# A change to a kernel

A Trainium2 kernel in raw Bass. Each change is traced through the code before it is run; then its result is given, and at the end why.

## The inputs

From the reference program:

~~~python
D_MODEL = 1024
BATCH = 1
SEQ = 256
DEPTH = 4
N_MIXERS = 3
D_FF = 2816
NORM_EPS = 1e-6
N_SUBLAYER_NORMS = 6
SWA_HEADS = 16
SWA_KV_HEADS = 4
SWA_GROUP = SWA_HEADS // SWA_KV_HEADS
SWA_HEAD_DIM = 64
SWA_WINDOW = 128
SWA_BLOCK = 128
GLA_HEADS = 4
GLA_DK = D_MODEL // 2
GLA_DV = D_MODEL
GLA_DK_HEAD = GLA_DK // GLA_HEADS
GLA_DV_HEAD = GLA_DV // GLA_HEADS
GLA_GATE_RANK = 16
GLA_GATE_TEMP = 16.0
GLA_CHUNK = 64
GLA_NORM_EPS = 1e-5
RWKV_HEAD_SIZE = 64
RWKV_HEADS = D_MODEL // RWKV_HEAD_SIZE
RWKV_DECAY_LORA = 64
RWKV_AAA_LORA = 64
RWKV_GATE_LORA = 160
RWKV_LNX_EPS = 64e-5
RWKV_N_SHIFT = 6
N_SWA_LAYERS = (DEPTH + 2) // 3
N_GLA_LAYERS = (DEPTH + 1) // 3
N_RWKV_LAYERS = DEPTH // 3
_first_inputs = first_inputs
_narrow_inputs = first_inputs
DEPTH_2 = 2
GRID_W = 64
CTX_LEN = 256
N_MIXERS_2 = 4
QBLOCK = 128
ROPE_BASE = 10000.0
LN_EPS = 1e-5
RMS_EPS = 1e-6
NEG_INF = -1e30
DEEPNORM_ALPHA = (2.0 * DEPTH_2) ** 0.25
DEEPNORM_BETA = (8.0 * DEPTH_2) ** -0.25
def setup_inputs(seed=0):
    out = dict(first_inputs(seed))
    for name, value in second_inputs(seed + 1).items():
        if name != "x":
            out[name + "_2"] = value
    return out
def setup_inputs(seed=0):
    import zlib
    import numpy as np
    out = dict(_drawn_inputs(seed))
    spreads = {}
    factors = {'ctx_2': 5.071,
     'ada_b_2': 8.0,
     'ffn_conv_b_2': 37.92,
     'mla_w_in_2': 4.305,
     'mla_q_norm_2': 8.0,
     'mla_kv_norm_2': 8.0,
     'mla_w_qb_2': 7.373,
     'mla_w_kvb_2': 4.338,
     'mla_w_o_2': 4.186,
     'na_rpb_2': 64.0}
    for name, (base, spread) in spreads.items():
        noise = np.random.default_rng([zlib.crc32(name.encode()), seed]).standard_normal(out[name].shape)
        drawn = base * np.exp(spread * noise) if base else spread * noise
        out[name] = jnp.asarray(drawn.astype(out[name].dtype))
    for name, factor in factors.items():
        out[name] = (out[name] * factor).astype(out[name].dtype)
    return out
~~~

## The kernel

This version passes the check below. Parts that the changes do not touch are left out, as marked.

~~~python
from contextlib import ExitStack
import concourse.bass as bass
from concourse import mybir
# ... lines 4 to 16 stand in the diff
EXPM = 0.6065306597126334
ENGINES = ("pe", "act", "dve", "pool")
MULT, ADD, SUB, MAXOP, MINOP, POW = ALU.mult, ALU.add, ALU.subtract, ALU.max, ALU.min, ALU.pow
CONSTS = [("ident", 128), ("swamask", 256), ("namask", 256), ("lev", 7 * 128), ("lev0t", 128),
# ... lines 21 to 23 left out
NCONST = 0
for _name, _n in CONSTS:
    CAT[_name] = (NCONST, _n)
    NCONST += _n
# ... lines 28 to 35 stand in the diff
        self.pre = []
        return (self.sem, self.n)
    def quiet(self, fn, *after):
        self.items.append((self.pre + list(after), fn, None, 0))
        self.pre = []
    def dma(self, fn, sem, *after):
        self.items.append((self.pre + list(after), fn, sem, 16))
        self.pre = []
    def last(self):
        return (self.sem, self.n)
    def emit(self, eng):
# ... lines 47 to 62 left out
        for after, fn, sem, by in self.items:
# ... lines 64 to 67 left out
class Chunk:
    def __init__(self, buf, sem, prev):
        self.buf, self.sem, self.prev = buf, sem, prev
        self.ready = None
        self.free = None
        self.held = False
class Ring:
    def __init__(self, q, bufs, sems):
        self.q, self.bufs, self.sems = q, bufs, sems
        self.cur = [None] * len(bufs)
        self.count = [0] * len(bufs)
        self.i = 0
# ... lines 80 to 88 left out
    def load(self, *parts):
        c = self.take()
        for n, (view, src) in enumerate(parts):
            self.count[c.slot] += 16
            self.q.dma(lambda e, d=view(c.buf), s=src: e.dma_start(d, s), c.sem, c.prev if n == 0 else None)
        c.ready = (c.sem, self.count[c.slot])
        return c
    def borrow(self):
        c = self.take()
        c.held = True
        return c
class Bank:
    def __init__(self, ap):
        self.ap, self.free = ap, None
class Rot:
    def __init__(self, things):
        self.things, self.i = things, 0
    def next(self):
        x = self.things[self.i % len(self.things)]
        self.i += 1
        return x
class Buf:
    def __init__(self, ap):
        self.ap, self.free = ap, None
# ... lines 113 to 116 left out
def mm(K, out, lhsT, rhs, start, stop, *after):
    K.pe.quiet(lambda e: e.matmul(out, lhsT, rhs, start=start, stop=stop), *after)
def mml(K, out, lhsT, rhs, start, stop, *after):
    return K.pe.do(lambda e: e.matmul(out, lhsT, rhs, start=start, stop=stop), *after)
def group(K, out, pairs, *after):
    n = len(pairs)
    t = None
    for i, (l, r) in enumerate(pairs):
        f = mml if i == n - 1 else mm
        t = f(K, out, l, r, i == 0, i == n - 1, *(after if i == 0 else ()))
    return t
# ... lines 128 to 131 left out
def act(K, out, in_, func, *after, scale=1.0, bias=0.0, accum=None):
    return K.act.do(lambda e: e.activation(out, in_, func, bias=bias, scale=scale, accum_out=accum), *after)
def tt(K, out, a, b, op, *after, q=None):
    return (q or K.dve).do(lambda e: e.tensor_tensor(out, a, b, op), *after)
# ... lines 136 to 139 left out
def stt(K, out, a, s, b, op0, op1, *after):
    return K.dve.do(lambda e: e.scalar_tensor_tensor(out=out, in0=a, scalar=s, in1=b, op0=op0, op1=op1), *after)
def red(K, out, a, op, *after):
    return K.dve.do(lambda e: e.tensor_reduce(out, a, AX.X, op), *after)
def cp(K, out, a, *after):
    return K.dve.do(lambda e: e.tensor_copy(out, a), *after)
def acp(K, out, a, *after):
    return act(K, out, a, ACT.Copy, *after)
def recip(K, out, a, *after):
    return K.dve.do(lambda e: e.reciprocal(out, a), *after)
def barrier(K):
    marks = [K.q[n].last() for n in ENGINES if K.q[n].n]
    for n in ENGINES:
# ... lines 153 to 165 stand in the diff
    a = K.smallbuf[:, K.stop:K.stop + n]
    K.stop += n
    return a
def v3(ap, b):
    return ap.rearrange("p (a b) -> p a b", b=b)
def row(K, src, n):
    return K.rows.load((lambda b: b[:, 0:n], src.partition_broadcast(128)))
def rowv(ap2, i):
    return ap2[i]
def bank2(K, i):
    return K.ps[:, i:i + 2, :].rearrange("p a b -> p (a b)")
# ... lines 177 to 181 left out
def rms_in(K, gcol, eps=1e-6):
    xt = K.xt3(T)
    rot = Rot(K.banks[0:4])
    done = []
    for t in range(2):
        ss, rs = small(K, 1), small(K, 1)
# ... lines 188 to 190 left out
        for half in range(2):
# ... lines 192 to 200 left out
def turn(K, src, dst, t, rot, *after):
    done = []
    for half in range(2):
        b = rot.next()
        for i in range(4):
            f = 4 * half + i
            tk = tpose(K, b.ap[:, i * 128:(i + 1) * 128], src[:, f * 128:(f + 1) * 128], i == 3,
                       list(after) if i == 0 else None, b.free if i == 0 else None)
        o = dst[:, 4 * half:4 * half + 4, t * 128:(t + 1) * 128]
        b.free = acp(K, o, v3(b.ap, 128), tk) if half else cp(K, o, v3(b.ap, 128), tk)
        done.append(b.free)
    return done
def post(K, t, src, grow, coef, *after):
    ss, rs = small(K, 1), small(K, 1)
    a = act(K, K.junk, src, ACT.Square, *after, accum=ss)
    a = rms_cols(K, rs, ss, D, 1e-6, coef, a)
# ... lines 217 to 223 stand in the diff
    return c
def projA(K, w, c0, ncols, x, ntok, rot, evac, *after, kt=8):
    i = 0
    step = min(ncols, SLOT // kt // 128 * 128)
    for c in range(0, ncols, step):
        n = min(step, ncols - c)
        ch = wA(K, w, c0 + c, n, kt)
        for j in range(0, n, 128):
            m = min(128, n - j)
            b = rot.next()
            tk = group(K, b.ap[0:m, 0:ntok], [(ch.v[:, k, j:j + m], x[:, k, 0:ntok]) for k in range(kt)],
# ... lines 235 to 237 left out
        ch.free = tk
def projB(K, w, c0, ncols, x, tiles, bankof, evac, *after, kt=8):
    for i, c in enumerate(range(0, ncols, 512)):
# ... lines 241 to 243 left out
        for k0 in range(0, kt, per):
            kn = min(per, kt - k0)
            ch = K.w.load((lambda b, kn=kn, n=n: v3(b[:, 0:kn * n], n),
# ... lines 247 to 249 left out
        for t in tiles:
            b = bankof(t, i)
            tk = None
            for k0, kn, ch in chs:
                for k in range(kn):
                    kk = k0 + k
                    first, last = kk == 0, kk == kt - 1
                    f = mml if last else mm
                    tk = f(K, b.ap[:, 0:n], x[:, kk, t * 128:(t + 1) * 128], ch.v[:, k, :], first, last,
                           ch.ready if k == 0 else None, b.free if first else None, list(after) if first else None)
            b.free = evac(t, i, b, tk)
        for k0, kn, ch in chs:
            ch.free = tk
def out_proj(K, w, x, tiles, *after):
    done = {}
    def bankof(t, i):
        return K.banks[2 * (t if len(tiles) > 2 else t + 2) + i]
    def evac(t, i, b, tk):
        done.setdefault(t, []).append(tk)
# ... lines 269 to 319 stand in the diff
    PT = Rot([Buf(arena(K, 512)) for _ in range(3)])
    SB = Rot([Buf(arena(K, 512)) for _ in range(2)]) if any(u["mask"] is not None for j in jobs for u in j["units"]) else None
    TB = Rot(K.banks[3:6])
    OB = Rot(K.banks[6:8])
    units = []
    for j in jobs:
        j["den"] = small(K, 8)
        j["nm"] = small(K, 8)
        for u in j["units"]:
            u["job"] = j
            u["last"] = u is j["units"][-1]
# ... lines 331 to 335 left out
    def soft(u):
# ... lines 337 to 339 left out
        src, t, scale = b.ap, u["ts"], u["scale"]
        if u["mask"] is not None:
            sb = SB.next()
            t = stt(K, v3(sb.ap, Kn), v3(b.ap, Kn), scale, bc(u["mask"], 1, [128, G, Kn]), MULT, ADD, t, sb.free)
            b.free = t
            src, scale = sb.ap, 1.0
# ... lines 346 to 351 left out
        for g in range(G):
            te = act(K, p.ap[:, g * Kn:(g + 1) * Kn], src[:, g * Kn:(g + 1) * Kn], ACT.Exp, t, p.free,
                     scale=scale, bias=nm[:, g:g + 1], accum=j["den"][:, s0 + g:s0 + g + 1])
# ... lines 355 to 370 left out
        b.free = u["tp"]
    def values(u):
# ... lines 373 to 383 left out
        if u["last"]:
            den = j["den"]
# ... lines 386 to 409 left out
def heads_out(K, dst, bank, den, after):
    return tt(K, v3(dst, 64), v3(bank, 64), bc(den, 2, [128, 8, 64]), MULT, after)
def swa(K, layer, j):
    barrier(K)
    w, bq = K.I["swa_w_qkv"][j], K.I["swa_b_qkv"][j]
    xt = K.xt3(T)
    xd = rms_in(K, K.col("norm_g", layer * 48 + 16, 8))
    QT, KT, V = v3(arena(K, 2048), T), v3(arena(K, 1024), T), v3(arena(K, 512), 256)
    O = v3(arena(K, 2048), D)
    brow = row(K, bq[1280:1536], 256)
    sink = row(K, K.I["swa_sinks"][j], 16)
    rot = Rot(K.banks[0:6])
    qd, kd, vd = [], [], []
# ... lines 423 to 427 left out
    for g0 in (0, 2):
        ch = K.w.load(*[(lambda b, n=n: v3(b, 256)[:, :, n * 64:(n + 1) * 64],
# ... lines 430 to 438 left out
        ch.free = tk
# ... lines 440 to 444 left out
    brow.free = vd[-1]
    ready = [qd[-1], kd[-1], vd[-1]]
    odone = {0: [], 1: []}
# ... lines 448 to 451 left out
    sink.free = skd
# ... lines 453 to 455 left out
        for half in range(2):
# ... lines 457 to 479 left out
    rot = Rot(K.banks[0:4])
# ... lines 481 to 483 left out
    grow = row(K, K.I["norm_g"][layer, 3], D)
    for t in range(2):
        y, tk = ys[t]
        bo.free = tt(K, O[:, t, :], y, bo.buf, ADD, tk, bo.ready, td[t])
        post(K, t, O[:, t, :], grow, 1.0, bo.free)
def gla(K, layer):
    barrier(K)
    w = K.I["gla_w_in"][0]
    xt = K.xt3(T)
    xd = rms_in(K, K.col("norm_g", layer * 48 + 16, 8))
    QT, KT, BT, E = [v3(arena(K, 1024), T) for _ in range(4)]
    V, GO = v3(arena(K, 2048), D), v3(arena(K, 2048), D)
# ... lines 496 to 498 left out
    rot = Rot(K.banks)
    ch = wA(K, w, 3072, 16)
    wg = K.w.load((lambda b: b[0:16, 0:512], K.I["gla_w_gate2"][0]))
    bg = row(K, K.I["gla_b_gate"][0], 512)
    b = rot.next()
    tk = group(K, b.ap[0:16, 0:T], [(ch.v[:, k, :], xt[:, k, :]) for k in range(8)], ch.ready, b.free, xd)
    ch.free = tk
    b.free = tg = acp(K, GL[0:16, :], b.ap[0:16, 0:T], tk)
# ... lines 507 to 510 left out
        tk = mml(K, b.ap, GL[0:16, t * 128:(t + 1) * 128], wg.buf[0:16, 0:512], True, True, tg, wg.ready, b.free)
        z, la = Z[:, t, :], LA[:, t, :]
        b.free = a = tt(K, z, b.ap, bg.buf[:, 0:512], ADD, tk, bg.ready)
# ... lines 514 to 518 left out
    wg.free = tk
    bg.free = a
# ... lines 521 to 526 left out
        tk = mml(K, b.ap[:, 128:256], LA[:, 1, hs], K.c("incl"), False, True)
        b.free = cp(K, BT[:, h, :], b.ap[:, 0:T], tk)
        bd.append(b.free)
    qk = []
    def evqk(i, b, tk):
        r = act(K, QT[:, i, :] if i < 4 else KT[:, i - 4, :], b.ap[:, 0:T], ACT.Copy, tk,
                scale=128.0 ** -0.5 if i < 4 else 1.0)
# ... lines 534 to 536 left out
    vd, gd = [], []
# ... lines 538 to 551 left out
        zd.append(K.pool.do(lambda e, x=x: e.memset(x, 0.0), bd))
    tmp = K.junk[:, 0:512]
# ... lines 554 to 561 left out
        b.free = pd[t] = tt(K, PP[t], v3(b.ap, 128), bc(K.c("ident"), 1, [128, 4, 128]), MULT, tk)
    efree = None
    tfree = None
    for l in range(8):
# ... lines 566 to 569 left out
        a1 = tt(K, two["e"][:, :, 1, :], two["b"][:, :, 1, :], ref, SUB, bd, efree)
# ... lines 571 to 594 left out
    O = v3(E.rearrange("p h t -> p (h t)"), 256)
    O2 = v3(BT.rearrange("p h t -> p (h t)"), 256)
    od = []
    for t in range(2):
# ... lines 599 to 608 left out
        ss, rs = small(K, 4), small(K, 4)
# ... lines 610 to 615 left out
        ng.free = a
        a = tt(K, dst, dst, v3(GO[:, t, :], 256), MULT, a, gd[-1])
        od.append(a)
    rot = Rot(K.banks[0:4])
    td = [turn(K, (O if t == 0 else O2).rearrange("p a b -> p (a b)"), xt, t, rot, od, gd[-1]) for t in range(2)]
    ys = out_proj(K, K.I["gla_w_o"][0], xt, (0, 1), td)
    grow = row(K, K.I["norm_g"][layer, 3], D)
    for t in range(2):
        post(K, t, ys[t][0], grow, 1.0, ys[t][1])
def every_other(ap, n):
    return ap.rearrange("p (m two d) -> p two m d", two=2, d=64)[:, n]
# ... lines 627 to 643 stand in the diff
    HW, HA, HG = K.tmp[:, 0, 0:256], K.tmp[:, 0, 256:512], v3(K.tmp[:, 0, 512:1024], 256)
    rot = Rot(K.banks)
    d = tt(K, xx[:, :, 1:T], x[:, :, 0:T - 1], x[:, :, 1:T], SUB, xd)
    d = ts(K, xx[:, :, 0:1], x[:, :, 0:1], -1.0, MULT, d)
    mfree = [None, None]
    def mix(i, which):
        m = (M0, M1)[which]
        for k in range(8):
            r = stt(K, m[:, k, :], xx[:, k, :], K.col("rwkv_mu", i * 8 + k, 1), x[:, k, :], MULT, ADD, d,
                    mfree[which])
        return m, r
    def lora(i, which, wname, n, outs, func):
        m, r = mix(i, which)
        ch = wA(K, I[wname][0], 0, n)
# ... lines 658 to 665 left out
        ch.free = tk
# ... lines 667 to 675 left out
        for half in range(2):
# ... lines 677 to 683 left out
        tk = mml(K, b.ap[:, 0:T], w2.buf[0:64, 1024 + k * 128:1024 + (k + 1) * 128], HA[0:64, :], True, True,
                 t_ha, b.free)
        b.free = t_a = act(K, AT[:, k, :], b.ap[:, 0:T], ACT.Sigmoid, tk, bias=K.col("rwkv_a0", k, 1))
    w2.free = tk
    g2 = K.w.load((lambda b: b[:, 0:1024], I["rwkv_g2"][0][0:128, :]),
                  (lambda b: b[0:32, 1024:2048], I["rwkv_g2"][0][128:160, :]))
    gd = []
    for t in range(2):
        for half in range(2):
# ... lines 693 to 698 left out
    g2.free = tk
# ... lines 700 to 721 left out
    rot = Rot(K.banks[0:7])
# ... lines 723 to 727 left out
        tk = mml(K, b.ap[:, 0:T], K.c("blk"), sq[:, k, :], True, True, a, b.free)
        rn = M1[:, k, :]
        a = ts(K, rn, b.ap[:, 0:T], 1e-24, MAXOP, tk)
        b.free = a
# ... lines 732 to 743 left out
    bb.free = bd
    E = Rot([Buf(M0[:, 2 * i:2 * i + 2, :].rearrange("p a b -> p (a b)")) for i in range(4)])
    HT = Rot([Buf(M1[:, i, :]) for i in range(8)])
    tod = []
    hatd = {}
    for k in range(8):
        for t in range(2):
# ... lines 751 to 771 left out
            else:
# ... lines 773 to 779 left out
                acp(K, KTO[:, k * 128:(k + 1) * 128], bt.ap[:, 0:128], tk)
                bt.free = acp(K, BTO[:, k * 128:(k + 1) * 128], bt.ap[:, 128:256])
                tod.append(bt.free)
            tt(K, RT[:, k, s], RT[:, k, s], eb.ap[:, 0:128], MULT, o1)
            tt(K, KT[:, k, s], KT[:, k, s], e.ap[:, 0:128], MULT)
            tt(K, BT[:, k, s], BT[:, k, s], e.ap[:, 0:128], MULT)
            o2 = tt(K, KK[:, k, s], KK[:, k, s], e.ap[:, 128:256], MULT)
# ... lines 787 to 796 stand in the diff
    ident4 = bc(K.c("ident"), 1, [128, 4, 128])
    strict4, incl4 = bc(K.c("strict"), 1, [128, 4, 128]), bc(K.c("incl"), 1, [128, 4, 128])
    lev4 = [bc(K.c("lev")[:, l * 128:(l + 1) * 128], 1, [128, 4, 128]) for l in range(7)]
    lev0t = bc(K.c("lev0t"), 1, [128, 4, 128])
    rot = Rot(K.banks)
    sd = {}
    yd = {0: [], 1: []}
    prevu = [mixed, K.dve.last(), K.act.last()]
    for t in range(2):
        for hh in range(2):
            s = slice(t * 128, (t + 1) * 128)
# ... lines 808 to 903 left out
    lg, lb = row(K, I["rwkv_lnx_g"][0], D), row(K, I["rwkv_lnx_b"][0], D)
    od = []
    for t in range(2):
        y3 = v3(Y[:, t, :], 64)
        mu, ss, rs = small(K, 16), small(K, 16), small(K, 16)
        tmp = K.tmp[:, t, :]
# ... lines 910 to 917 left out
        lg.free = a
        a = tt(K, Y[:, t, :], Y[:, t, :], lb.buf, ADD, a, lb.ready)
        lb.free = a
# ... lines 921 to 924 left out
        c.free = [od[-1], K.pe.last()]
        c.held = False
    ot = v3(K.xtbuf[:, 2048:4096], T)
    rot = Rot(K.banks[0:4])
    td = [turn(K, Y[:, t, :], ot, t, rot, od[t]) for t in range(2)]
    ys = out_proj(K, I["rwkv_w_o"][0], ot, (0, 1), td)
    grow = row(K, I["norm_g"][layer, 3], D)
    for t in range(2):
        post(K, t, ys[t][0], grow, 1.0, ys[t][1])
def ada(K):
# ... lines 935 to 939 left out
    for i in range(2):
        b = K.banks[i]
        w = K.I["ada_w_2"][i]
        for c in range(24):
            ch = wA(K, w, c * 256, 256)
            for s in range(2):
                f = 2 * c + s
                tk = group(K, b.ap[:, 2 * f:2 * f + 2],
                           [(ch.v[:, k, s * 128:(s + 1) * 128], s3[:, k, :]) for k in range(8)], ch.ready, a, b.free)
            ch.free = tk
        m = K.mod[i]
        r = tt(K, m, b.ap[:, 0:96].rearrange("p (f two) -> p f two", two=2),
# ... lines 952 to 960 stand in the diff
                k = half * 4 + q
                dg = K.diag[:, (s * 8 + k) * 128 % 1024:(s * 8 + k) * 128 % 1024 + 128]
                a = ts(K, dg, K.c("ident"), K.mod[i][:, f0 + k, s:s + 1], MULT, done.get("pe"))
                tk = mml(K, b.ap[:, q * 128:(q + 1) * 128], K.c("ones"), dg, True, True, a, b.free)
            b.free = done[s, half] = acp(K, K.gb[:, s, half * 512:(half + 1) * 512], b.ap, tk)
        done["pe"] = tk
    return [done[x] for x in done if x != "pe"]
def hrow(K, t):
    return K.h[:, t, :] if t < 2 else K.hc[:, t - 2, :]
def mod_in(K, i, f_shift, f_scale, tiles, rot, *after):
    xt = K.xt3(512)
    done = []
    for t in tiles:
        s = t // 2
        for half in range(2):
            b = rot.next()
            for q in range(4):
                k = 4 * half + q
                tk = tpose(K, b.ap[:, q * 128:(q + 1) * 128], hrow(K, t)[:, k * 128:(k + 1) * 128], q == 3,
                           b.free, list(after))
            for q in range(4):
                k = 4 * half + q
                o, src = xt[:, k, t * 128:(t + 1) * 128], b.ap[:, q * 128:(q + 1) * 128]
                sc, sh = K.mod[i][:, f_scale + k, s:s + 1], K.mod[i][:, f_shift + k, s:s + 1]
                if half:
                    r = act(K, o, src, ACT.Identity, tk, scale=sc, bias=sh)
                else:
                    r = ts(K, o, src, sc, MULT, tk, s2=sh, op1=ADD)
            b.free = r
            done.append(r)
    return done
def layer_norm(K, t, y, lg, lb, gd, *after):
    h = hrow(K, t)
    z = K.tmp[:, t % 2, :]
    a = tt(K, z, y, K.gb[:, t // 2, :], MULT, gd, *after)
    a = stt(K, z, h, ALPHA, z, MULT, ADD, a)
    st, mv, rs = small(K, 12), small(K, 2), small(K, 1)
    K.dve.do(lambda e: e.bn_stats(st[:, 0:6], z[:, 0:512]), a)
    a = K.dve.do(lambda e: e.bn_stats(st[:, 6:12], z[:, 512:1024]))
    a = K.dve.do(lambda e: e.bn_aggr(mv, st), a)
    a = rsqrt(K, rs, ts(K, rs, mv[:, 1:2], 1e-5, ADD, a))
    a = ts(K, z, z, mv[:, 0:1], SUB, a, s2=rs, op1=MULT)
    a = tt(K, z, z, lg.buf, MULT, a, lg.ready)
    lg.free = a
# ... lines 1005 to 1070 stand in the diff
    CQ, CKV = v3(arena(K, 1536), 512), v3(arena(K, 1024), 512)
    V = v3(arena(K, 4096), D)
    QR = [v3(K.gb[:, n, :], T) for n in range(2)]
    PE_ = arena(K, 512)
    A = arena(K, 672)
# ... lines 1076 to 1078 left out
    c1 = [K.w.load((lambda b: v3(b[:, 0:4 * 512], 512), w[k0 * 128:(k0 + 4) * 128, 0:512].rearrange("(k p) n -> p k n", p=128)))
          for k0 in (0, 4)]
    c2 = wA(K, w, 512, 160)
    afree = None
    for t in range(4):
# ... lines 1084 to 1090 left out
        b1.free = b2.free = a
        for lo, n in ((0, 384), (384, 256)):
            ss, rs = small(K, 1), small(K, 1)
# ... lines 1094 to 1100 left out
        b1.free = r
        for q in range(2):
            tpose(K, b2.ap[:, q * 128:(q + 1) * 128], A[:, 384 + q * 128:384 + (q + 1) * 128], False, e, b2.free)
        tk = tpose(K, b2.ap[0:96, 256:384], A[:, 576:672], True)
        afree = tk
        cd.append(tt(K, CKV[:, :, s], v3(b2.ap[:, 0:256], 128), bc(K.col("mla_kv_norm_2", 0, 2), 2, [128, 2, 128]), MULT, tk))
        b2.free = r = cp(K, PE_[0:96, s], b2.ap[0:96, 256:384], tk)
        pd.append(r)
    for c in c1 + [c2]:
        c.free = t2
    def rope(dst, x, sw, n, *after):
        shp = [32, n, T]
        c = tt(K, dst, x, bc(cos[64:96, :], 1, shp), MULT, *after)
        tmp = v3(K.tmp[64:96, 0, 0:n * T], T)
# ... lines 1115 to 1117 left out
    tk = mml(K, b.ap[0:96, 0:T], R[0:96, 0:96], PE_[0:96, 0:T], True, True, pd, b.free)
    pe3 = v3(PE_[64:96, 0:T], T)
    b.free = rp = rope(pe3, pe3, v3(b.ap[64:96, 0:T], T), 1, tk)
    wv = I["mla_w_kvb_2"][0].rearrange("(k p) (h n) -> p k h n", p=128, n=128)
    vd = []
    for half in range(2):
        ch = K.w.load(*[(lambda b, k=k: b[:, k * 512:(k + 1) * 512].rearrange("p (h n) -> p h n", n=64),
# ... lines 1125 to 1131 left out
        ch.free = tk
    qfree = [None, None]
    scale = 96.0 ** -0.5
# ... lines 1135 to 1138 left out
        rot = Rot(K.banks[0:3])
# ... lines 1140 to 1162 left out
        cq.free = ck.free = tk
        state[g] = d
    odone = {}
    for g in range(4):
        for part in range(2):
            us = []
            for t in (0, 1):
# ... lines 1170 to 1181 left out
                else:
                    for h0 in (0, 2):
# ... lines 1184 to 1190 left out
                        us.append(dict(G=2, Kn=256, scores=sc, scale=scale, mask=None,
                                       slots=[t * 4 + h0, t * 4 + h0 + 1],
# ... lines 1193 to 1196 left out
            def ev(bank, den, after, g=g, part=part):
                for t in range(2):
                    r = tt(K, v3(O[part][:, t, g * 256:(g + 1) * 256], 64), v3(bank[:, t * 256:(t + 1) * 256], 64),
                           bc(den[:, t * 4:t * 4 + 4], 2, [128, 4, 64]), MULT, after, vd[-1], lfree)
                odone[part] = r
# ... lines 1202 to 1204 left out
    rot = Rot(K.banks[0:8])
    td = []
    for t in range(4):
        td += turn(K, O[t // 2][:, t % 2, :], xt, t, rot, odone[t // 2], t2)
# ... lines 1209 to 1215 stand in the diff
    for b in K.banks:
        b.free = [x for x in (b.free,) if x] + [K.act.last(), K.dve.last()]
    done = {}
    def bankof(t, h):
        return K.banks[2 * t + h]
    def evac(t, h, b, tk):
        done.setdefault(t, []).append(tk)
        return None
    projB(K, w, 0, D, xt, range(nt), bankof, evac, td)
    lg, lb = row(K, K.I["ln1_g_2"][i], D), row(K, K.I["ln1_b_2"][i], D)
    for t in range(nt):
        layer_norm(K, t, bank2(K, 2 * t), lg, lb, gd, done[t])
# ... lines 1228 to 1237 stand in the diff
    xt = K.xt3(512)
    xd = mod_in(K, i, 0, 8, range(4), rot)
# ... lines 1240 to 1246 stand in the diff
        return kd[-1]
    def evv(t, n, b, tk):
        vd.append(cp(K, V[:, t, n * 512:(n + 1) * 512], b.ap, tk))
        return vd[-1]
    projA(K, w, 0, D, xt, T, rot, evq, xd)
    projA(K, w, D, D, xt, 512, rot, evk)
    projB(K, w, 2 * D, D, xt, range(4), lambda t, n: rot.next(), evv)
    ready = [qd[-1], kd[-1], vd[-1]]
    rpb = I["na_rpb_2"]
    jobs, odone, bias = [], {}, {}
    def load_bias(t, half):
        parts = []
        for r in range(2):
            for m in range(4):
                off = half * 8 * 465 + (m - (2 * t + r) + 7) * 31 + 15 - 63
                src = bass.AP(rpb.tensor, rpb.offset + off, [[1, 64], [465, 8], [1, 64]])
                parts.append((lambda b, r=r, m=m: v3(b, 256)[r * 64:(r + 1) * 64, :, m * 64:(m + 1) * 64], src))
        bias[t, half] = K.w.load(*parts)
    for t in range(2):
        for half in range(2):
            us = []
            for s in range(8):
                def sc(ap, free, t=t, half=half, s=s):
                    h = half * 8 + s
                    p = (h % 2) * 64
                    q = QT[p:p + 64, h // 2, t * 128:(t + 1) * 128]
                    ch = bias[t, half]
                    mm(K, ap[:, 0:256], q, KT[p:p + 64, h // 2, 256:512], True, True, ready, free)
                    mm(K, ap[:, 256:512], q, KT[p:p + 64, h // 2, 0:256], True, False)
                    r = mml(K, ap[:, 256:512], K.c("flip"), v3(ch.buf, 256)[:, s, :], False, True, ch.ready)
                    ch.free = r
                    return r
                h = half * 8 + s
                us.append(dict(G=1, Kn=512, scores=sc, scale=0.125, mask=K.namask, slots=[s],
# ... lines 1281 to 1287 stand in the diff
    rot = Rot(K.banks)
# ... lines 1289 to 1298 stand in the diff
    for j in range(2):
        b = I["swa_b_qkv"][j]
        out.append(("swa_b%d" % j, [b[0:1024].rearrange("(r p) -> r p", p=128)]
                    + [("dup", b[1024:1280].rearrange("(r p) -> r p", p=64))], 12))
# ... lines 1303 to 1315 left out
def setup(K):
    I = K.I
# ... lines 1318 to 1322 left out
    K.colat = {}
    r = 0
    n = 0
    for name, srcs, rows in vec_rows(I):
        K.colat[name] = r
        for src in srcs:
            dup = isinstance(src, tuple)
            if dup:
                src = src[1]
# ... lines 1332 to 1342 left out
    K.ncol = r
# ... lines 1344 to 1347 left out
        tk = tpose(K, b.ap[:, 0:m], stage[0:m, j, :], True, (s_v, n), (s_c, 16))
        b.free = cp(K, K.cols[:, j * 128:j * 128 + m], b.ap[:, 0:m], tk)
# ... lines 1350 to 1356 left out
    K.entry = [(s_x, 16), (s_c, 16)]
def program(nc, I, out, stages):
    K = Core()
    K.nc, K.I = nc, I
    with ExitStack() as ctx:
        def sb(name, n):
            return ctx.enter_context(nc.sbuf_tensor(name, [128, n], F32))[:, :]
        K.sem = lambda n: ctx.enter_context(nc.semaphore(n))
        K.q = {n: Queue(K.sem("s_" + n), n != "pe") for n in ENGINES}
        K.pe, K.act, K.dve, K.pool = [K.q[n] for n in ENGINES]
        K.spq = Queue(K.sem("s_sp"))
        K.ps = ctx.enter_context(nc.psum_tensor("ps", [128, 8, 512], F32))[:, :, :]
        K.banks = [Bank(K.ps[:, i, :]) for i in range(8)]
        ring = sb("ring", NSLOT * SLOT)
        K.w = Ring(K.spq, [ring[:, i * SLOT:(i + 1) * SLOT] for i in range(NSLOT)],
                   [K.sem("s_w%d" % i) for i in range(NSLOT)])
        rows = sb("rows", NROW * D)
        K.rows = Ring(K.spq, [rows[:, i * D:(i + 1) * D] for i in range(NROW)],
                      [K.sem("s_r%d" % i) for i in range(NROW)])
        K.h = v3(sb("h", 2 * D), D)
        K.hc = K.xn = v3(sb("hc", 2 * D), D)
        K.xtbuf = sb("xt", 4096)
        K.xt3 = lambda n: v3(K.xtbuf[:, 0:8 * n], n)
        K.junk = sb("junk", D)
        K.diag = K.junk
        K.tmp = v3(sb("tmp", 2 * D), D)
        K.gb = v3(sb("gb", 2 * D), D)
        K.cst = sb("cst", NCONST)
        K.cols = sb("cols", 896)
        K.namask = sb("namaskrow", 512)
# ... lines 1387 to 1399 stand in the diff
        plan = []
        for layer in range(4):
            plan.append(lambda layer=layer: ffn(K, layer, 0))
            plan.append([lambda: swa(K, 0, 0), lambda: gla(K, 1), lambda: rwkv(K, 2), lambda: swa(K, 3, 1)][layer])
            plan.append(lambda layer=layer: ffn(K, layer, 1))
        def load_ctx():
            barrier(K)
            s = K.sem("s_ctx")
            K.spq.dma(lambda e: e.dma_start(K.hc, I["ctx_2"][0].rearrange("(t p) d -> p t d", p=128)), s,
                      [K.q[n].last() for n in ENGINES])
# ... lines 1410 to 1416 stand in the diff
        barrier(K)
        s_out = K.sem("s_out")
        K.spq.dma(lambda e: e.dma_start(out[0].rearrange("(t p) d -> p t d", p=128), K.h), s_out,
                  [K.q[n].last() for n in ENGINES])
# ... lines 1421 to 1423 left out
        block = ctx.enter_context(nc.Block())
        @block.sync
        def _(e):
            K.spq.emit(e)
        @block.tensor
        def _(e):
            K.pe.emit(e)
        @block.scalar
        def _(e):
            K.act.emit(e)
        @block.vector
        def _(e):
            K.dve.emit(e)
        @block.gpsimd
        def _(e):
            K.pool.emit(e)
def constants():
# ... lines 1441 to 1445 left out
    lo = np.clip(qc - 8, 0, 48)
# ... lines 1447 to 1466 left out
    rot = np.zeros((128, 96))
# ... lines 1468 to 1470 left out
    c["mhalf"] = np.full((128, 1), -0.5)
    c["flip"] = ((p // 64 == j // 64) & (p % 64 == 63 - j % 64)) * 8.0
    return np.ascontiguousarray(np.concatenate([c[n].astype(np.float32) for n, _ in CONSTS], 1))
_INS = ['x', 'norm_g', 'ffn_w_in', 'ffn_w_out', 'swa_w_qkv', 'swa_b_qkv', 'swa_sinks', 'swa_w_o', 'swa_b_o',
        'gla_w_in', 'gla_w_gate2', 'gla_b_gate', 'gla_norm_g', 'gla_w_o', 'rwkv_mu', 'rwkv_w_rkv', 'rwkv_w0',
        'rwkv_w1', 'rwkv_w2', 'rwkv_a0', 'rwkv_a1', 'rwkv_a2', 'rwkv_g1', 'rwkv_g2', 'rwkv_k_k', 'rwkv_k_a',
        'rwkv_r_k', 'rwkv_lnx_g', 'rwkv_lnx_b', 'rwkv_w_o', 'c_2', 'ctx_2', 'c_ctx_2', 'ada_w_2', 'ada_b_2',
# ... lines 1478 to 1484 stand in the diff
    from concourse import mybir as _mybir
    from concourse.bass_utils import run_bass_kernel_spmd as _run
    nc = _bacc.Bacc("TRN2", target_bir_lowering=False, num_devices=1)
    arrays, args = {}, {}
    for name in _INS:
        a = _np.ascontiguousarray(inputs[name])
        arrays[f"in_{name}_dram"] = a
        args[name] = nc.dram_tensor(f"in_{name}_dram", a.shape, _mybir.dt.from_np(a.dtype), kind="ExternalInput").ap()
    cst = constants()
    arrays["in_cst_dram"] = cst
    args["cst"] = nc.dram_tensor("in_cst_dram", cst.shape, F32, kind="ExternalInput").ap()
# ... lines 1496 to 1499 left out
~~~

## The check

Each version is built for the chip and then run in the instruction-level simulator with its race detector on. The run must end, and the outputs must be finite and agree with the reference within bounds. A version can fail by a data race, a semaphore race, a deadlock, NaN or inf, wrong values, a read of memory that it has not written, or a refusal by the build. The simulator fills memory that was never written with NaN and refuses most reads of bytes that still belong to an earlier tile.

## Change 1, to the kernel above

~~~diff
--- before.py
+++ after.py
@@ -4,13 +4,15 @@
 ALU = mybir.AluOpType
 ACT = mybir.ActivationFunctionType
 F32 = mybir.dt.float32
+F32R = mybir.dt.float32r
 AX = mybir.AxisListType
 D = 1024
 F = 2816
 NF = F // 128
 T = 256
 SLOT = 2048
-NSLOT = 9
+NSLOT = 6
+NPIECE = 6
 NROW = 3
 ALPHA = 4.0 ** 0.25
 NEG = -1e30
@@ -28,8 +30,8 @@
 class Queue:
     def __init__(self, sem, chained=False):
         self.sem, self.n, self.items, self.pre, self.chained = sem, 0, [], [], chained
-    def do(self, fn, *after):
-        if self.chained and self.n:
+    def do(self, fn, *after, loose=False):
+        if self.chained and self.n and not loose:
             after = after + ((self.sem, self.n),)
         self.n += 1
         self.items.append((self.pre + list(after), fn, self.sem, 1))
@@ -153,13 +155,12 @@
         K.q[n].pre = list(marks)
     for b in K.banks:
         b.free = None
-    K.top = 0
     K.stop = 0
-def arena(K, n):
-    a = K.arena[:, K.top:K.top + n]
-    K.top += n
-    assert K.top <= K.arena.shape[1], (K.top, K.arena.shape)
-    return a
+    K.phase.close()
+    K.phase = ExitStack()
+def arena(K, n, dt=F32):
+    K.serial += 1
+    return K.phase.enter_context(K.nc.sbuf_tensor("a%d" % K.serial, [128, n], dt))[:, :]
 def small(K, n):
     if K.stop + n > K.smallbuf.shape[1]:
         raise ValueError("small")
@@ -217,7 +218,7 @@
     tmp = K.tmp[:, t % 2, :]
     a = stt(K, tmp, src, rs, grow.buf, MULT, MULT, a, grow.ready)
     grow.free = a
-    return tt(K, K.h[:, t, :], K.h[:, t, :], tmp, ADD, a, q=K.pool)
+    return tt(K, K.h[:, t, :], K.h[:, t, :], tmp, ADD, a)
 def wA(K, w, c0, n, kt=8):
     c = K.w.load((lambda b: v3(b[:, 0:kt * n], n), w[:, c0:c0 + n].rearrange("(k p) n -> p k n", p=128)))
     c.v = v3(c.buf[:, 0:kt * n], n)
@@ -269,51 +270,93 @@
         return None
     projB(K, w, 0, D, x, tiles, bankof, evac, *after)
     return {t: (bank2(K, 2 * (t if len(tiles) > 2 else t + 2)), done[t]) for t in tiles}
+def split(K, hi, lo, src, after, free=None):
+    a = K.act.do(lambda e: e.activation(hi, src, ACT.Copy), after, free, loose=True)
+    b = K.dve.do(lambda e: e.tensor_tensor(lo, src, hi.bitcast(F32), SUB), a, after, free, loose=True)
+    return [a, b]
+class Pieces:
+    def __init__(self, K, n):
+        self.K = K
+        self.slots = Rot([(Buf(arena(K, 1024, F32R)), arena(K, 1024, F32R)) for _ in range(n)])
+    def split(self, chunk, src, b):
+        hi, lo = self.slots.next()
+        done = split(self.K, v3(hi.ap, b), v3(lo, b), src, chunk.ready, hi.free)
+        chunk.free = (chunk.free or []) + done
+        return hi, v3(hi.ap, b), v3(lo, b), done
+def group3(K, out, triples, first, last, *after):
+    n = len(triples)
+    tk = None
+    for i, ((lh, ll), (rh, rl)) in enumerate(triples):
+        mm(K, out, lh, rh, first and i == 0, False, *(after if i == 0 else ()))
+        mm(K, out, lh, rl, False, False)
+        f = mml if i == n - 1 else mm
+        tk = f(K, out, ll, rh, False, last and i == n - 1)
+    return tk
+def ffn_core(K, w_in, w_out, xh, xl, xdone, gated):
+    pieces = Pieces(K, NPIECE)
+    hT = Rot([Buf(arena(K, T)) for _ in range(2)])
+    hS = Rot([(Buf(arena(K, T, F32R)), arena(K, T, F32R)) for _ in range(3)])
+    rot = Rot(K.banks[0:4])
+    raw = {}
+    def up_pieces(j):
+        jj, s = j // 2, j % 2
+        if s == 0:
+            raw["g"], raw["u"] = [wA(K, w_in, c, 256) for c in (jj * 256, F + jj * 256)]
+        return [pieces.split(raw[n], raw[n].v[:, :, s * 128:(s + 1) * 128], 128) for n in "gu"]
+    def down_piece(j):
+        jj, s = j // 2, j % 2
+        if s == 0:
+            raw["o"] = K.w.load((lambda b: v3(b, D), w_out[jj * 256:(jj + 1) * 256, :].rearrange("(f p) n -> p f n", p=128)))
+        return pieces.split(raw["o"], v3(raw["o"].buf[:, s * D:(s + 1) * D], D), D)
+    def down(j, hb, hl, th, o):
+        buf, oh, ol, od = o
+        r = []
+        for t in range(2):
+            ts_ = slice(t * 128, (t + 1) * 128)
+            for half in range(2):
+                cs = slice(half * 512, (half + 1) * 512)
+                tk = group3(K, K.banks[4 + 2 * t + half].ap, [((hb.ap[:, ts_], hl[:, ts_]), (oh[:, 0, cs], ol[:, 0, cs]))],
+                            j == 0, j == NF - 1, th, od)
+            r.append(tk)
+        hb.free = buf.free = tk
+        return r
+    pend = None
+    gu = up_pieces(0)
+    o = down_piece(0)
+    for j in range(NF):
+        ahead = up_pieces(j + 1) if j + 1 < NF else None
+        b = rot.next()
+        for n, (buf, wh, wl, done) in enumerate(gu):
+            buf.free = tk = group3(K, b.ap[:, n * T:(n + 1) * T],
+                                   [((wh[:, k, :], wl[:, k, :]), (xh[:, k, :], xl[:, k, :])) for k in range(8)],
+                                   True, True, done, b.free, xdone)
+        if pend:
+            down(*pend)
+        full = hT.next()
+        hb, hl = hS.next()
+        b.free = th = gated(j, b, full, tk)
+        full.free = th = split(K, hb.ap, hl, full.ap, th, hb.free)
+        pend = (j, hb, hl, th, o)
+        o = down_piece(j + 1) if j + 1 < NF else None
+        gu = ahead
+    return down(*pend)
 def ffn(K, layer, which):
     barrier(K)
     w_in, w_out = K.I["ffn_w_in"][layer, which], K.I["ffn_w_out"][layer, which]
     xt = K.xt3(T)
+    grow = row(K, K.I["norm_g"][layer, 1 if which == 0 else 5], D)
     xdone = rms_in(K, K.col("norm_g", layer * 48 + (0 if which == 0 else 4) * 8, 8))
-    grow = row(K, K.I["norm_g"][layer, 1 if which == 0 else 5], D)
-    hT = Rot([Buf(arena(K, T)) for _ in range(4)])
-    sg = Rot([Buf(arena(K, T)) for _ in range(3)])
-    rot = Rot(K.banks[0:4])
-    pend = []
-    def down(j, buf, tk, ch):
-        for t in range(2):
-            for half in range(2):
-                b = K.banks[4 + 2 * t + half]
-                f = mml if t == 1 and half == 1 else mm
-                r = f(K, b.ap, buf.ap[:, t * 128:(t + 1) * 128], ch.v[:, j % 2, half * 512:(half + 1) * 512],
-                      j == 0, j == NF - 1, tk, ch.ready)
-        buf.free = r
-        if j % 2:
-            ch.free = r
+    xh, xl = v3(arena(K, 2048, F32R), T), v3(arena(K, 2048, F32R), T)
+    xd = split(K, xh, xl, xt, xdone)
+    sg = Rot([Buf(K.tmp[:, 0, n * T:(n + 1) * T]) for n in range(3)])
+    def gated(j, b, full, tk):
+        sb = sg.next()
+        ta = act(K, sb.ap, b.ap[:, 0:T], ACT.Silu, tk, sb.free)
+        sb.free = r = tt(K, full.ap, sb.ap, b.ap[:, T:2 * T], MULT, ta, full.free)
         return r
-    for jj in range(NF // 2):
-        g = wA(K, w_in, jj * 256, 256)
-        u = wA(K, w_in, F + jj * 256, 256)
-        o = K.w.load((lambda b: v3(b, D), w_out[jj * 256:(jj + 1) * 256, :].rearrange("(f p) n -> p f n", p=128)))
-        o.v = v3(o.buf, D)
-        for s in range(2):
-            j = 2 * jj + s
-            b = rot.next()
-            tg = group(K, b.ap[:, 0:T], [(g.v[:, k, s * 128:(s + 1) * 128], xt[:, k, :]) for k in range(8)],
-                       g.ready, b.free, xdone)
-            tu = group(K, b.ap[:, T:2 * T], [(u.v[:, k, s * 128:(s + 1) * 128], xt[:, k, :]) for k in range(8)],
-                       u.ready)
-            sb, hb = sg.next(), hT.next()
-            ta = act(K, sb.ap, b.ap[:, 0:T], ACT.Silu, tu, sb.free)
-            th = tt(K, hb.ap, sb.ap, b.ap[:, T:2 * T], MULT, ta, tu, hb.free)
-            sb.free = th
-            b.free = th
-            pend.append((j, hb, th, o))
-            if len(pend) > 1:
-                down(*pend.pop(0))
-        g.free, u.free = tg, tu
-    last = down(*pend.pop(0))
+    last = ffn_core(K, w_in, w_out, xh, xl, xd, gated)
     for t in range(2):
-        post(K, t, bank2(K, 4 + 2 * t), grow, 0.5, last)
+        post(K, t, bank2(K, 4 + 2 * t), grow, 0.5, last[t])
 def attention(K, jobs):
     S = Rot(K.banks[0:3])
     P = Rot([Buf(arena(K, 512)) for _ in range(3)])
@@ -627,17 +670,17 @@
 def rwkv(K, layer):
     barrier(K)
     I = K.I
-    lent = [K.w.borrow() for _ in range(5)]
+    lent = [K.w.borrow() for _ in range(2)]
     lfree = [c.prev for c in lent]
-    RT, KT, BT, KK = [v3(c.buf, T) for c in lent[0:4]]
-    V = v3(lent[4].buf, D)
+    RT, KT = [v3(c.buf, T) for c in lent]
+    BT, KK = [v3(arena(K, 2048), T) for _ in range(2)]
+    V = v3(arena(K, 2048), D)
     x = K.xt3(T)
     xx = v3(K.xtbuf[:, 2048:4096], T)
     xd = rms_in(K, K.col("norm_g", layer * 48 + 16, 8))
-    a0 = K.top
-    AT, M0, M1 = [v3(arena(K, 2048), T) for _ in range(3)]
-    SG = v3(arena(K, 2048), D)
-    a1 = K.top
+    work = arena(K, 8192)
+    AT, M0, M1 = [v3(work[:, n * 2048:(n + 1) * 2048], T) for n in range(3)]
+    SG = v3(work[:, 6144:8192], D)
     G = K.gb
     RTI, ATI = v3(arena(K, 1024), 128), v3(arena(K, 1024), 128)
     KTO, BTO = arena(K, 1024), arena(K, 1024)
@@ -787,10 +830,7 @@
             e.free = eb.free = o2
             hatd[t] = o2
     hd = [hatd[0], hatd[1], tod[-1]]
-    top = K.top
-    K.top = a0
-    GT, TN, TT, XB, AK, RB, RK, GLV = [v3(arena(K, 1024), 128) for _ in range(8)]
-    K.top = top
+    GT, TN, TT, XB, AK, RB, RK, GLV = [v3(work[:, n * 1024:(n + 1) * 1024], 128) for n in range(8)]
     Zs, Us = K.xtbuf[:, 0:512], K.xtbuf[:, 512:1024]
     S1 = v3(K.xtbuf[:, 1024:2048], 128)
     Y = K.xn
@@ -952,9 +992,9 @@
                bc(K.col("ada_b_2", i * 48, 48), 2, [128, 48, 2]), ADD, tk)
         for j in (8, 32):
             r = ts(K, m[:, j:j + 8, :], m[:, j:j + 8, :], 1.0, ADD, r)
-def gate_rows(K, i, f0, nt, rot):
+def gate_rows(K, i, f0, sides, rot):
     done = {}
-    for s in range(nt // 2):
+    for s in sides:
         for half in range(2):
             b = rot.next()
             for q in range(4):
@@ -1005,66 +1045,47 @@
     a = tt(K, h, z, lb.buf, ADD, a, lb.ready)
     lb.free = a
     return a
-def conv_ffn(K, i, nt):
+def conv_ffn(K, i, part):
     barrier(K)
-    ntok = nt * 128
-    xt = K.xt3(512)
+    xt = K.xt3(512)[:, :, part * T:(part + 1) * T]
+    tiles = (2 * part, 2 * part + 1)
     rot = Rot(K.banks)
-    gd = gate_rows(K, i, 40, nt, rot)
-    xd = mod_in(K, i, 24, 32, range(nt), rot)
-    w = K.I["ffn_w_in_2"][i]
-    HT = v3(arena(K, NF * ntok), ntok)
-    ca = Rot([Buf(K.tmp[:, 0, n * 512:n * 512 + ntok]) for n in range(2)])
-    cg = Rot([Buf(K.tmp[:, 1, n * 512:n * 512 + ntok]) for n in range(2)])
+    gd = gate_rows(K, i, 40, (part,), rot)
+    xd = mod_in(K, i, 24, 32, tiles, rot)
+    xh, xl = v3(arena(K, 2048, F32R), T), v3(arena(K, 2048, F32R), T)
+    xd = split(K, xh, xl, xt, xd)
+    ca = Rot([Buf(K.tmp[:, 0, n * 512:(n + 1) * 512]) for n in range(2)])
     def cw(tap, f):
         return K.col("conv_w%d" % i, tap * 44 + f, 1)
-    def seg(ap, lo, hi):
-        return ap.rearrange("p (s t) -> p s t", t=T)[:, :, lo:hi]
-    def conv(b, buf, f, tk):
-        u = b.ap[:, 0:ntok]
-        a = act(K, buf.ap, u, ACT.Identity, tk, buf.free, scale=cw(1, f), bias=K.col("conv_b%d" % i, f, 1))
-        a = stt(K, seg(buf.ap, 1, T), seg(u, 0, T - 1), cw(0, f), seg(buf.ap, 1, T), MULT, ADD, a)
-        a = stt(K, seg(buf.ap, 0, T - 1), seg(u, 1, T), cw(2, f), seg(buf.ap, 0, T - 1), MULT, ADD, a)
-        b.free = a
-        return a
-    for jj in range(NF // 2):
-        wa, wg = wA(K, w, jj * 256, 256), wA(K, w, F + jj * 256, 256)
-        for s in range(2):
-            f = 2 * jj + s
-            ba, bg = rot.next(), rot.next()
-            ss = slice(s * 128, (s + 1) * 128)
-            ta = group(K, ba.ap[:, 0:ntok], [(wa.v[:, k, ss], xt[:, k, 0:ntok]) for k in range(8)], wa.ready, ba.free, xd)
-            tg = group(K, bg.ap[:, 0:ntok], [(wg.v[:, k, ss], xt[:, k, 0:ntok]) for k in range(8)], wg.ready, bg.free)
-            a, g = ca.next(), cg.next()
-            ra, rg = conv(ba, a, f, ta), conv(bg, g, NF + f, tg)
-            r = act(K, g.ap, g.ap, ACT.Silu, rg)
-            hd = tt(K, HT[:, f, :], a.ap, g.ap, MULT, ra, r, q=K.pool)
-            a.free = g.free = hd
-        wa.free, wg.free = ta, tg
+    def gated(j, b, full, tk):
+        c = ca.next()
+        r = []
+        for n in range(2):
+            f = n * NF + j
+            u, o = b.ap[:, n * T:(n + 1) * T], c.ap[:, n * T:(n + 1) * T]
+            a = act(K, o, u, ACT.Identity, tk, c.free, scale=cw(1, f), bias=K.col("conv_b%d" % i, f, 1))
+            r.append(a)
+        for n in range(2):
+            f = n * NF + j
+            u, o = b.ap[:, n * T:(n + 1) * T], c.ap[:, n * T:(n + 1) * T]
+            a = stt(K, o[:, 1:T], u[:, 0:T - 1], cw(0, f), o[:, 1:T], MULT, ADD, r[1])
+            a = stt(K, o[:, 0:T - 1], u[:, 1:T], cw(2, f), o[:, 0:T - 1], MULT, ADD, a)
+        s = act(K, c.ap[:, T:2 * T], c.ap[:, T:2 * T], ACT.Silu, a)
+        c.free = q = tt(K, full.ap, c.ap[:, 0:T], c.ap[:, T:2 * T], MULT, s, full.free)
+        return q
+    last = ffn_core(K, K.I["ffn_w_in_2"][i], K.I["ffn_w_out_2"][i], xh, xl, xd, gated)
     lg, lb = row(K, K.I["ln2_g_2"][i], D), row(K, K.I["ln2_b_2"][i], D)
-    for jj in range(NF // 2):
-        o = K.w.load((lambda b: v3(b, D), K.I["ffn_w_out_2"][i][jj * 256:(jj + 1) * 256, :].rearrange("(f p) n -> p f n", p=128)))
-        ov = v3(o.buf, D)
-        for s in range(2):
-            f = 2 * jj + s
-            for t in range(nt):
-                for half in range(2):
-                    b = K.banks[2 * t + half]
-                    e = mml if t == nt - 1 and half == 1 else mm
-                    tk = e(K, b.ap, HT[:, f, t * 128:(t + 1) * 128], ov[:, s, half * 512:(half + 1) * 512],
-                           f == 0, f == NF - 1, o.ready, hd, b.free)
-        o.free = tk
-    for t in range(nt):
-        layer_norm(K, t, bank2(K, 2 * t), lg, lb, gd, tk)
+    for n, t in enumerate(tiles):
+        layer_norm(K, t, bank2(K, 4 + 2 * n), lg, lb, gd, last[n])
 def mla(K):
     barrier(K)
     I = K.I
     i = 0
-    lent = [K.w.borrow() for _ in range(6)]
+    lent = [K.w.borrow() for _ in range(3)]
     lfree = [c.prev for c in lent]
     QB = [v3(c.buf, 512) for c in lent[0:2]]
-    KB = [v3(c.buf, 512) for c in lent[2:4]]
-    O = [v3(c.buf, D) for c in lent[4:6]]
+    KB = [v3(arena(K, 2048), 512) for _ in range(2)]
+    O = [v3(lent[2].buf, D), v3(arena(K, 2048), D)]
     rot = Rot(K.banks)
     xt = K.xt3(512)
     xd = mod_in(K, i, 0, 8, range(4), rot)
@@ -1209,7 +1230,7 @@
     for c in lent:
         c.free = [K.pe.last(), odone[0], odone[1]]
         c.held = False
-    gd = gate_rows(K, i, 16, 4, rot)
+    gd = gate_rows(K, i, 16, (0, 1), rot)
     return finish_mixer(K, i, I["mla_w_o_2"][0], 4, td, gd)
 def finish_mixer(K, i, w, nt, td, gd):
     xt = K.xt3(512)
@@ -1228,10 +1249,8 @@
 def na(K):
     barrier(K)
     I, i = K.I, 1
-    lent = [K.w.borrow() for _ in range(2)]
-    lfree = [c.prev for c in lent]
-    QT = v3(lent[0].buf, T)
-    O = v3(lent[1].buf, D)
+    QT = v3(arena(K, 2048), T)
+    O = v3(arena(K, 2048), D)
     KT = v3(arena(K, 4096), 512)
     V = v3(arena(K, 4096), D)
     rot = Rot(K.banks)
@@ -1240,7 +1259,7 @@
     w = I["na_w_qkv_2"][0]
     qd, kd, vd = [], [], []
     def evq(n, b, tk):
-        qd.append(acp(K, QT[:, n, :], b.ap[:, 0:T], tk, lfree))
+        qd.append(acp(K, QT[:, n, :], b.ap[:, 0:T], tk))
         return qd[-1]
     def evk(n, b, tk):
         kd.append(acp(K, KT[:, n, :], b.ap, tk))
@@ -1281,7 +1300,7 @@
                                values=[[V[:, b, h * 64:(h + 1) * 64] for b in (2, 3, 0, 1)]]))
             us[0]["before"] = lambda t=t, half=half: load_bias(t, half)
             def ev(bank, den, after, t=t, half=half):
-                odone[t] = heads_out(K, O[:, t, half * 512:(half + 1) * 512], bank, den, [after, lfree])
+                odone[t] = heads_out(K, O[:, t, half * 512:(half + 1) * 512], bank, den, after)
                 return odone[t]
             jobs.append(dict(units=us, evac=ev))
     attention(K, jobs)
@@ -1289,10 +1308,7 @@
     td = []
     for t in range(2):
         td += turn(K, O[:, t, :], xt, t, rot, odone[t], ready)
-    for c in lent:
-        c.free = [K.pe.last(), odone[1]]
-        c.held = False
-    gd = gate_rows(K, i, 16, 2, rot)
+    gd = gate_rows(K, i, 16, (0,), rot)
     finish_mixer(K, i, I["na_w_o_2"][0], 2, td, gd)
 def vec_rows(I):
     out = [("norm_g", [I["norm_g"].rearrange("a b (r p) -> (a b r) p", p=128)], 192)]
@@ -1387,13 +1403,13 @@
         K.smallbuf = sb("small", 640)
         mod = sb("mod", 192)
         K.mod = [mod[:, i * 96:(i + 1) * 96].rearrange("p (f two) -> p f two", two=2) for i in range(2)]
-        left = (nc.sbuf_bytes_remaining() if callable(nc.sbuf_bytes_remaining) else nc.sbuf_bytes_remaining) // 4
-        K.arena = sb("arena", min(left - 64, 16384))
+        K.phase = ExitStack()
+        K.serial = 0
         K.c2 = lambda n, m: K.cst[:, CAT[n][0]:CAT[n][0] + m]
         K.c = lambda n: K.c2(n, CAT[n][1])
         K.ident = K.c("ident")
         K.col = lambda n, i, m: K.cols[:, K.colat[n] + i:K.colat[n] + i + m]
-        K.top = K.stop = 0
+        K.stop = 0
         setup(K)
         entry = K.entry
         first = True
@@ -1410,7 +1426,7 @@
             for n in ENGINES:
                 K.q[n].pre.append((s, 16))
             ada(K)
-        plan += [load_ctx, lambda: mla(K), lambda: conv_ffn(K, 0, 4), lambda: na(K), lambda: conv_ffn(K, 1, 2)]
+        plan += [load_ctx, lambda: mla(K), lambda: conv_ffn(K, 0, 0), lambda: conv_ffn(K, 0, 1), lambda: na(K), lambda: conv_ffn(K, 1, 0)]
         for n, f in enumerate(plan):
             if n in stages:
                 f()
@@ -1478,7 +1494,7 @@
         'ln1_g_2', 'ln1_b_2', 'ln2_g_2', 'ln2_b_2', 'ffn_w_in_2', 'ffn_conv_w_2', 'ffn_conv_b_2', 'ffn_w_out_2',
         'mla_w_in_2', 'mla_q_norm_2', 'mla_kv_norm_2', 'mla_w_qb_2', 'mla_w_kvb_2', 'mla_w_o_2', 'na_w_qkv_2',
         'na_rpb_2', 'na_w_o_2']
-STAGES = range(17)
+STAGES = range(18)
 def kernel(**inputs):
     import numpy as _np
     import concourse.bacc as _bacc
~~~

### Trace

1. Hunks in order.
 - Header: `F32R` added; `NSLOT` 9 to 6; `NPIECE = 6`.
 - `Queue.do` gains `loose`, which drops the engine's wait on its own last tick.
 - `barrier` and `arena`: one big tensor becomes separate `sbuf_tensor`s in `K.phase`, closed at each barrier.
 - `post`: the add into `K.h` moves from pool to dve.
 - `ffn` becomes `split`, `Pieces`, `group3`, `ffn_core`: fp32r hi/lo pieces, banks 0-3 for up, 4-7 for down, `sg` in `K.tmp[:, 0]`.
 - `rwkv`: 2 lent slots instead of 5, with `BT`, `KK`, `V`, `work` in the arena.
 - `gate_rows` takes `sides`; `conv_ffn` takes `part` and handles 256 tokens.
 - `mla`: 3 lent slots instead of 6. `na`: none.
 - Plan and `STAGES`: 18.

2. Space. The printed fixed buffers are, in bytes: ring 6·2048·4 = 49152, rows 12288, h 8192, hc 8192, xt 16384, junk 4096, tmp 8192, gb 8192, cols 3584, namaskrow 2048, small 2560, mod 768. The sum is 123648, plus `cst` of an unprinted size.
 `ffn`: pieces 6·2·1024 = 12288 floats, hT 512, hS 1536, xh and xl 4096; total 18432 floats = 73728 bytes.
 `rwkv`: 6144 + 8192 + 4096 = 18432 floats, the same.
 `mla`: 7840 + 6144 + 3072 in `attention` = 17056, plus any unprinted.
 `na`: 4096 + 8192 + 4096 = 16384.
 The old `rwkv` needed 12288 floats in an arena capped at `left - 64`, and it fitted. The ring shrinks by 3·2048 = 6144 floats, so at least 12288 + 64 + 6144 = 18496 floats are left. 18432 fits, by 256 bytes at worst.

3. Are phase tensors reused before old readers finish? `barrier` puts the marks of all engines into each engine queue's `pre`, and `do` and `quiet` both attach `self.pre`, with `loose` too. Later items on that engine sit behind the first. The SP queue gets no marks, but its loads write ring and rows only, guarded by `c.prev`. The final `barrier(K)` closes the last phase before the outer stack unwinds. Closed.

4. Does `loose` lose a dependency? In `split`, act waits on `after` and `free`; dve waits on `a`, `after` and `free`.
 - Weight pieces: `after` is `chunk.ready`, `free` is the PE tick of the slot's last use.
 - Hidden pieces: `after` is the dve tick of `gated`, `free` the PE tick from `down`.
 - `xt`: `after` is the full `done` list of `rms_in` or `mod_in`. In `mod_in`, `r` is the last of four ops on one engine, so it covers the other three, each of which is chained.
 The following ordinary item waits for tick n, the loose one included. The Trainium skill states that ScalarE and VectorE are strict FIFO, so tick n cannot arrive ahead of tick n-1. No missing edge.

5. Piece rotation, 6 slots. gu0 takes 0,1; o0 takes 2; trip j=0: gu1 takes 3,4; the group on 0,1 sets their `free`; o1 takes 5. Trip j=1: gu2 takes 0,1 (freed at j=0); the group on 3,4; `down(0)` frees 2; o2 takes 2. Trip j=2: gu3 takes 3,4; `down(1)` frees 5; o3 takes 5. Middle trips repeat with period two. At j=21 `ahead` is None and no o is split; the returned `down(*pend)` uses j=21 and sets stop. Every `hi.free` is recorded before it is read. `lo` shares the guard of `hi`, and PE's last matmul `ll, rh` follows the reads of `rl`.

6. Raw ring. The order is g0,u0,o0,g1,u1,o1,g2; six slots hold two pairs. g2 reuses g0, whose two splits (j=0 and j=1) are already in `chunk.free`. o2 reuses o0 likewise. `chunk.free` is a list, a form already used for lent chunks. `take` is left out.

7. Can it deadlock? Trip j on act and dve: splits for j+1 wait on PE's group j-1; `gated(j)` waits on PE group j; the split of h waits on `gated` and on `down(j-3)`; the split of o(j+1) waits on `down(j-1)`, which PE issues right after group j and which needs only h(j-1) and o(j-1), both split before. PE group j needs splits issued in trip j-1. Every wait points backwards. No cycle.

8. PSUM. Up: g fills columns 0:256 with start at k=0 and ends, then u starts in 256:512 of the same bank. The start clears bits, not data, by the Trainium skill's PSUM page, and g is complete by then. Down: one group in each of banks 4-7, start only at j=0, all other matmuls start=False. Up uses banks 0-3, so it never clears theirs. `gated` reads on act, then on dve behind `ta` or `r[1]`; `b.free = th` is the last dve read of the bank in `ffn` and a later dve tick in `conv_ffn`.

9. In `conv_ffn` the down matmuls no longer wait on `b.free`. `gate_rows` takes banks 0,1 and `mod_in` takes 2 to 5, so could banks 4,5 still be read? The first up group waits on `xdone`, the split that itself waits on all of `mod_in`'s reads, and PE issues `down(0)` behind it. Closed by `split(K, xh, xl, xt, xd)`.

10. Shapes and dtypes. `v3(hi.ap, 128)` is [128,8,128] against a raw slice [128,8,128]; for o it is [128,1,1024] against the same. Both matmul operands are fp32r, written as fp32r by act and dve; the dve read uses `hi.bitcast(F32)`, the same size. The output is fp32, at most 512 columns. The dropped term lo·lo is second order, so values stay near fp32. The Trainium skill gives no fp32r rule that these operands break.

11. Conv values. The old `seg` cut tokens by T=256; now each part is one such segment, with taps on 1:T and 0:T-1. Filters f = j and NF + j match. `part=1` covers tiles 2,3: `xt` columns 256:512, `K.gb[:, 1]`, `K.hc`. In `gated`, chaining puts the n=0 act before `r[1]`. `layer_norm` takes banks 4+2n with `last[n]`, appended after both halves.

12. `K.tmp` as `sg`: three 256-wide pieces in row 0, each reused behind `sb.free`. `post(0)` overwrites it on dve after the last dve read, and act's writes were all read by then. The add on dve in `post` follows `a`.

13. Lent slots. `rwkv` leaves 6-2 = 4, before 9-5 = 4. `mla` leaves 3, before 3; c1 and c2 need exactly 3. `na` has 6; a bias chunk gets `ch.free` as its scores are issued. `work` is cut as 4·2048 and 8·1024, the same 8192 floats as a0 to a1. In `na`, `QT` and `O` are arena memory, ordered by the barrier, so dropping `lfree` is sound.

14. Plan length: 12 + 6 = 18 equals `range(18)`. Parts 0 and 1 both precede `na`, which reads all four tiles.

15. Weighing: no fault was found. The riskiest new access is the loose dve read of `src` and `hi` with reuse of `lo`; it is closed by `a, after, free` in `split` together with `buf.free = tk`. The space is tight but bounded by what the old code fitted. What remains is the left-out `take` and the builder's treatment of fp32r. The forecast is a pass.

Verdict before the run: it passes the check (chance of passing: 82 in 100).

### Result

The version passed the check.

## Why change 1 passed

A near version was refused by the build:

~~~text
AssertionError: ran out of SBUF while allocating tensor a236 (dt.float32[128, 512]); need 2048B, have 1600B (base=227744, top=229344)
  line 1429, in <lambda>: plan += [load_ctx, lambda: mla(K), lambda: conv_ffn(K, 0, 0), lambda: conv_ffn(K, 0, 1), lambda: na(K), lambda: conv_ffn(K, 1, 0)]
  line 1225, in mla: attention(K, jobs)
  line 363, in attention: PT = Rot([Buf(arena(K, 512)) for _ in range(3)])
  line 163, in arena: return K.phase.enter_context(K.nc.sbuf_tensor("a%d" % K.serial, [128, n], dt))[:, :]
~~~

From that version to this one:

~~~diff
--- before.py
+++ after.py
@@ -1082,9 +1082,9 @@
     I = K.I
     i = 0
-    lent = [K.w.borrow() for _ in range(2)]
+    lent = [K.w.borrow() for _ in range(3)]
     lfree = [c.prev for c in lent]
-    QB = [v3(c.buf, 512) for c in lent]
+    QB = [v3(c.buf, 512) for c in lent[0:2]]
     KB = [v3(arena(K, 2048), 512) for _ in range(2)]
-    O = [v3(arena(K, 2048), D) for _ in range(2)]
+    O = [v3(lent[2].buf, D), v3(arena(K, 2048), D)]
     rot = Rot(K.banks)
     xt = K.xt3(512)
~~~

The easiest place to break is SBUF space in `mla`. The change makes each phase's buffers separate `sbuf_tensor`s beside a ring cut from `NSLOT = 9` to `6`, which returns 3·2048 = 6144 floats per partition. The old `mla` borrowed six slots. This version borrows three and puts three buffers in the arena: two `KB` and one `O`, also 6144 floats. Its other printed arena requests are unchanged, so if the old ones fitted within `left - 64`, the new ones fit. The line that keeps this balance is `O = [v3(lent[2].buf, D), v3(arena(K, 2048), D)]`, with `borrow() for _ in range(3)`.

The near version borrowed two slots and put both `O` buffers in the arena: four buffers, 8192 floats, which is 2048 floats or 8192 bytes per partition more than here. The builder stopped in `mla`, at `PT` in `attention`: "need 2048B, have 1600B (base=227744, top=229344)". At the same point this version stands 8192 bytes lower, at 219552, with 9792 bytes free. Even three `PT` buffers need only 6144. The limit rule comes from the message; the balance comes from the code.

The three remaining ring slots also suffice for `c1` and `c2`, which are held together.

The trace in hindsight. The forecast was right. Step 2 decided the space question for `ffn` and `rwkv`: 18432 of at least 18496 floats. For `mla` it stopped at "17056, plus any unprinted", so the stage in which the near version failed was not closed there. Its own method closes it, since 6144 floats are added and 6144 returned. Step 15 named `split` as riskiest and space only as tight.

Step 3 is false in "writes ring and rows only": `load_ctx` also writes `K.hc` from that queue, ordered by `[K.q[n].last() for n in ENGINES]`.

The sums in step 2, the slot walk in step 5 and the lent counts in step 13 recount correctly. Step 6 rested on the left-out `take`, step 10 on fp32r handling. The pass settles both for the build and the simulator only; on a chip, not run.

To carry over. When borrowed ring slots become phase buffers and the ring shrinks, compare for each stage the floats moved into the arena with the floats the ring returns, `mla` included, even where some of its buffers are unprinted.
